# Per-half completion semaphores for the rotary exchange DMAs in the input projection

A Trainium2 kernel in raw Bass, reviewed for correctness before it was run.

## The reference

~~~python
import math
import jax, jax.numpy as jnp
from jax import lax
import numpy as np
D_MODEL = 1024
BATCH = 1
SEQ = 512
DEPTH = 1
N_HEADS_A = 8
HEAD_DIM_A = 64
N_IDX_HEADS = 16
IDX_DIM = 64
TOPK_MAX = 256
N_HEADS_B = 8
QK_NOPE_DIM = 64
QK_ROPE_DIM = 32
V_DIM_B = 64
Q_LORA = 384
KV_LORA = 256
D_MIX = N_HEADS_A * HEAD_DIM_A + N_HEADS_B * V_DIM_B
D_FF = 2816
ROPE_THETA = 10000.0
EPS = 1e-6
Q_BLOCK = 128
PROJ_SIZES = (
    N_HEADS_A * HEAD_DIM_A,
    HEAD_DIM_A,
    HEAD_DIM_A,
    N_IDX_HEADS * IDX_DIM,
    IDX_DIM,
    N_IDX_HEADS,
    Q_LORA,
    KV_LORA,
    QK_ROPE_DIM,
)
D_PROJ = sum(PROJ_SIZES)
def rmsnorm(x, g):
    xf = x.astype(jnp.float32)
    y = xf * lax.rsqrt(jnp.mean(xf * xf, axis=-1, keepdims=True) + EPS)
    return (y * g.astype(jnp.float32)).astype(x.dtype)
def swiglu(x, w_gate, w_up, w_down):
    return (jax.nn.silu(x @ w_gate) * (x @ w_up)) @ w_down
def rope_tables(seq_len, dim):
    pos = jnp.arange(seq_len, dtype=jnp.float32)
    inv_freq = ROPE_THETA ** (-jnp.arange(0, dim, 2, dtype=jnp.float32) / dim)
    ang = pos[:, None] * inv_freq[None, :]
    return jnp.cos(ang), jnp.sin(ang)
def apply_rope(x, cos, sin):
    shape = (cos.shape[0],) + (1,) * (x.ndim - 3) + (cos.shape[1],)
    c = cos.reshape(shape)
    s = sin.reshape(shape)
    xf = x.astype(jnp.float32)
    x1, x2 = jnp.split(xf, 2, axis=-1)
    return jnp.concatenate([x1 * c - x2 * s, x1 * s + x2 * c], axis=-1).astype(x.dtype)
def block_slice(a, start):
    return lax.dynamic_slice_in_dim(a, start, Q_BLOCK, axis=1)
def dsa_sparse_attention(q, k, v, q_idx, k_idx, w_idx):
    B, T = q.shape[0], q.shape[1]
    top_k = min(TOPK_MAX, T // 4)
    n_blocks = T // Q_BLOCK
    key_pos = jnp.arange(T)
    scale = HEAD_DIM_A ** -0.5
    idx_scale = (N_IDX_HEADS * IDX_DIM) ** -0.5
    def one_block(i):
        s0 = i * Q_BLOCK
        qb = block_slice(q, s0)
        qib = block_slice(q_idx, s0)
        wb = block_slice(w_idx, s0).astype(jnp.float32) * idx_scale
        qpos = s0 + jnp.arange(Q_BLOCK)
        causal = key_pos[None, :] <= qpos[:, None]
        idx_logits = jnp.einsum('bqhd,bsd->bqhs', qib, k_idx).astype(jnp.float32)
        score = jnp.einsum('bqh,bqhs->bqs', wb, jax.nn.relu(idx_logits))
        score = jnp.where(causal[None], score, -jnp.inf)
        _, sel = lax.top_k(score, top_k)
        valid = sel <= qpos[None, :, None]
        kg = jax.vmap(lambda kb, ib: kb[ib])(k, sel)
        vg = jax.vmap(lambda vb, ib: vb[ib])(v, sel)
        att = jnp.einsum('bqhd,bqkd->bqhk', qb, kg).astype(jnp.float32) * scale
        att = jnp.where(valid[:, :, None, :], att, -jnp.inf)
        p = jax.nn.softmax(att, axis=-1)
        return jnp.einsum('bqhk,bqkd->bqhd', p.astype(vg.dtype), vg)
    out = lax.map(one_block, jnp.arange(n_blocks))
    return jnp.moveaxis(out, 0, 1).reshape(B, T, N_HEADS_A * HEAD_DIM_A)
def mla_attention(c_q, c_kv, k_rope, g_q_lat, g_kv_lat, w_uq, w_ukv, cos_b, sin_b):
    B, T = c_q.shape[0], c_q.shape[1]
    n_blocks = T // Q_BLOCK
    key_pos = jnp.arange(T)
    scale = (QK_NOPE_DIM + QK_ROPE_DIM) ** -0.5
    q = (rmsnorm(c_q, g_q_lat) @ w_uq).reshape(B, T, N_HEADS_B, QK_NOPE_DIM + QK_ROPE_DIM)
    q_nope, q_pe = q[..., :QK_NOPE_DIM], q[..., QK_NOPE_DIM:]
    q_pe = apply_rope(q_pe, cos_b, sin_b)
    kv = (rmsnorm(c_kv, g_kv_lat) @ w_ukv).reshape(B, T, N_HEADS_B, QK_NOPE_DIM + V_DIM_B)
    k_nope, v = kv[..., :QK_NOPE_DIM], kv[..., QK_NOPE_DIM:]
    k_pe = apply_rope(k_rope, cos_b, sin_b)
    def one_block(i):
        s0 = i * Q_BLOCK
        qn = block_slice(q_nope, s0)
        qp = block_slice(q_pe, s0)
        qpos = s0 + jnp.arange(Q_BLOCK)
        causal = key_pos[None, :] <= qpos[:, None]
        s = (jnp.einsum('bqhd,bshd->bhqs', qn, k_nope)
             + jnp.einsum('bqhr,bsr->bhqs', qp, k_pe)).astype(jnp.float32) * scale
        s = jnp.where(causal[None, None], s, -jnp.inf)
        p = jax.nn.softmax(s, axis=-1)
        return jnp.einsum('bhqs,bshd->bqhd', p.astype(v.dtype), v)
    out = lax.map(one_block, jnp.arange(n_blocks))
    return jnp.moveaxis(out, 0, 1).reshape(B, T, N_HEADS_B * V_DIM_B)
def first_inputs(seed: int = 0) -> dict:
    key = jax.random.key(seed)
    ks = jax.random.split(key, 20)
    def w(k, shape, fan_in):
        return jax.random.normal(k, shape, jnp.float32) * (fan_in ** -0.5)
    def gain(k, shape):
        return 1.0 + 0.1 * jax.random.normal(k, shape, jnp.float32)
    L = DEPTH
    return {
        "x": jax.random.normal(ks[0], (BATCH, SEQ, D_MODEL), jnp.float32),
        "g_ffn1": gain(ks[1], (L, D_MODEL)),
        "w1_gate": w(ks[2], (L, D_MODEL, D_FF), D_MODEL),
        "w1_up": w(ks[3], (L, D_MODEL, D_FF), D_MODEL),
        "w1_down": w(ks[4], (L, D_FF, D_MODEL), D_FF),
        "g_mix": gain(ks[5], (L, D_MODEL)),
        "w_in": w(ks[6], (L, D_MODEL, D_PROJ), D_MODEL),
        "g_q_lat": gain(ks[7], (L, Q_LORA)),
        "g_kv_lat": gain(ks[8], (L, KV_LORA)),
        "w_uq": w(ks[9], (L, Q_LORA, N_HEADS_B * (QK_NOPE_DIM + QK_ROPE_DIM)), Q_LORA),
        "w_ukv": w(ks[10], (L, KV_LORA, N_HEADS_B * (QK_NOPE_DIM + V_DIM_B)), KV_LORA),
        "w_out": w(ks[11], (L, D_MIX, D_MODEL), D_MIX),
        "g_ffn2": gain(ks[12], (L, D_MODEL)),
        "w2_gate": w(ks[13], (L, D_MODEL, D_FF), D_MODEL),
        "w2_up": w(ks[14], (L, D_MODEL, D_FF), D_MODEL),
        "w2_down": w(ks[15], (L, D_FF, D_MODEL), D_FF),
        "g_final": gain(ks[16], (D_MODEL,)),
    }
def first_block(x, g_ffn1, w1_gate, w1_up, w1_down, g_mix, w_in, g_q_lat, g_kv_lat,
              w_uq, w_ukv, w_out, g_ffn2, w2_gate, w2_up, w2_down, g_final):
    B, T, _ = x.shape
    cos_a, sin_a = rope_tables(T, HEAD_DIM_A)
    cos_i, sin_i = rope_tables(T, IDX_DIM)
    cos_b, sin_b = rope_tables(T, QK_ROPE_DIM)
    split_points = [int(v) for v in np.cumsum(PROJ_SIZES)[:-1]]
    for l in range(DEPTH):
        x = x + 0.5 * swiglu(rmsnorm(x, g_ffn1[l]), w1_gate[l], w1_up[l], w1_down[l])
        h = rmsnorm(x, g_mix[l])
        p = h @ w_in[l]
        qa, ka, va, qi, ki, wi, cq, ckv, kr = jnp.split(p, split_points, axis=-1)
        qa = apply_rope(qa.reshape(B, T, N_HEADS_A, HEAD_DIM_A), cos_a, sin_a)
        ka = apply_rope(ka, cos_a, sin_a)
        qi = apply_rope(qi.reshape(B, T, N_IDX_HEADS, IDX_DIM), cos_i, sin_i)
        ki = apply_rope(ki, cos_i, sin_i)
        out_a = dsa_sparse_attention(qa, ka, va, qi, ki, wi)
        out_b = mla_attention(cq, ckv, kr, g_q_lat[l], g_kv_lat[l], w_uq[l], w_ukv[l], cos_b, sin_b)
        x = x + jnp.concatenate([out_a, out_b], axis=-1) @ w_out[l]
        x = x + 0.5 * swiglu(rmsnorm(x, g_ffn2[l]), w2_gate[l], w2_up[l], w2_down[l])
    return rmsnorm(x, g_final)
CTX_LEN = 256
GRID_W = 64
D_CONV = 1024
CONV_W = 3
N_Q_HEADS = 8
N_KV_HEADS = 2
HEAD_DIM = 128
GROUP = N_Q_HEADS // N_KV_HEADS
N_MOD = 9
Q_W = N_Q_HEADS * HEAD_DIM
KV_W = N_KV_HEADS * HEAD_DIM
PIECE_WIDTHS = (D_CONV, D_CONV, D_CONV, Q_W, KV_W, KV_W, 2 * D_MODEL)
D_IN = int(sum(PIECE_WIDTHS))
SPLITS = tuple(int(s) for s in np.cumsum(PIECE_WIDTHS)[:-1])
def rms_norm(x, g):
    xf = x.astype(jnp.float32)
    y = xf * lax.rsqrt(jnp.mean(xf * xf, axis=-1, keepdims=True) + EPS)
    return (y * g.astype(jnp.float32)).astype(x.dtype)
def modulate(h, shift, scale):
    return h * (1.0 + scale) + shift
def swiglu_2(h, w_in, w_out):
    a, b = jnp.split(h @ w_in, 2, axis=-1)
    return (jax.nn.silu(a) * b) @ w_out
def axial_rope_tables(n_tokens):
    rows = n_tokens // GRID_W
    row = jnp.repeat(jnp.arange(rows), GRID_W).astype(jnp.float32)
    col = jnp.tile(jnp.arange(GRID_W), rows).astype(jnp.float32)
    n_freq = HEAD_DIM // 4
    inv = ROPE_THETA ** (-jnp.arange(n_freq, dtype=jnp.float32) / n_freq)
    ang = jnp.stack([row[:, None] * inv, col[:, None] * inv], axis=1)
    return jnp.cos(ang), jnp.sin(ang)
def apply_axial_rope(x, cos, sin):
    xs = x.reshape(x.shape[:3] + (2, 2, HEAD_DIM // 4))
    x1, x2 = xs[..., 0, :], xs[..., 1, :]
    c = cos[None, :, None].astype(x.dtype)
    s = sin[None, :, None].astype(x.dtype)
    out = jnp.stack([x1 * c - x2 * s, x2 * c + x1 * s], axis=-2)
    return out.reshape(x.shape)
def short_conv(u, w):
    L = u.shape[1]
    pad = CONV_W // 2
    up = jnp.pad(u, ((0, 0), (pad, pad), (0, 0)))
    y = up[:, 0:L] * w[0]
    for j in range(1, CONV_W):
        y = y + up[:, j:j + L] * w[j]
    return y
def conv_branch(bg, cg, vc, conv_w):
    return bg * short_conv(cg * vc, conv_w)
def gqa_attend(q, k, v):
    s = jnp.einsum('btkgd,blkd->bkgtl', q, k, preferred_element_type=jnp.float32) * (HEAD_DIM ** -0.5)
    p = jax.nn.softmax(s, axis=-1).astype(v.dtype)
    return jnp.einsum('bkgtl,blkd->btkgd', p, v)
def latent_attention(q_lat, k_all, v_all):
    B, S = q_lat.shape[:2]
    nblk = S // Q_BLOCK
    qb = q_lat.reshape(B, nblk, Q_BLOCK, N_KV_HEADS, GROUP, HEAD_DIM).swapaxes(0, 1)
    ob = lax.map(lambda qi: gqa_attend(qi, k_all, v_all), qb)
    return ob.swapaxes(0, 1).reshape(B, S, Q_W)
def split_heads(q, k, v, q_g, k_g):
    B, L = q.shape[:2]
    q = rms_norm(q.reshape(B, L, N_Q_HEADS, HEAD_DIM), q_g)
    k = rms_norm(k.reshape(B, L, N_KV_HEADS, HEAD_DIM), k_g)
    v = v.reshape(B, L, N_KV_HEADS, HEAD_DIM)
    return q, k, v
def merge_branches(y_conv, o_attn, gate_logits, w_bc, w_ba, w_out):
    g_conv, g_attn = jnp.split(jax.nn.sigmoid(gate_logits), 2, axis=-1)
    return (g_conv * (y_conv @ w_bc) + g_attn * (o_attn @ w_ba)) @ w_out
def second_inputs(seed: int = 0) -> dict:
    key = jax.random.key(seed)
    ks = jax.random.split(key, 24)
    def nrm(k, shape, scale):
        return jax.random.normal(k, shape, jnp.float32) * scale
    def gain(k, shape):
        return 1.0 + 0.1 * jax.random.normal(k, shape, jnp.float32)
    L = DEPTH
    return {
        "x": nrm(ks[0], (BATCH, SEQ, D_MODEL), 1.0),
        "c": nrm(ks[1], (BATCH, D_MODEL), 1.0),
        "ctx": nrm(ks[2], (BATCH, CTX_LEN, D_MODEL), 1.0),
        "c_ctx": nrm(ks[3], (D_MODEL,), 1.0),
        "w_mod": nrm(ks[4], (L, D_MODEL, N_MOD * D_MODEL), 0.5 * D_MODEL ** -0.5),
        "b_mod": nrm(ks[5], (L, N_MOD * D_MODEL), 0.02),
        "norm1_g": gain(ks[6], (L, D_MODEL)),
        "norm2_g": gain(ks[7], (L, D_MODEL)),
        "norm3_g": gain(ks[8], (L, D_MODEL)),
        "ffn1_w_in": nrm(ks[9], (L, D_MODEL, 2 * D_FF), D_MODEL ** -0.5),
        "ffn1_w_out": nrm(ks[10], (L, D_FF, D_MODEL), D_FF ** -0.5),
        "w_in": nrm(ks[11], (L, D_MODEL, D_IN), D_MODEL ** -0.5),
        "conv_w": nrm(ks[12], (L, CONV_W, D_CONV), CONV_W ** -0.5),
        "q_norm_g": gain(ks[13], (L, HEAD_DIM)),
        "k_norm_g": gain(ks[14], (L, HEAD_DIM)),
        "w_branch_conv": nrm(ks[15], (L, D_CONV, D_MODEL), D_CONV ** -0.5),
        "w_branch_attn": nrm(ks[16], (L, Q_W, D_MODEL), Q_W ** -0.5),
        "w_out": nrm(ks[17], (L, D_MODEL, D_MODEL), D_MODEL ** -0.5),
        "ffn2_w_in": nrm(ks[18], (L, D_MODEL, 2 * D_FF), D_MODEL ** -0.5),
        "ffn2_w_out": nrm(ks[19], (L, D_FF, D_MODEL), D_FF ** -0.5),
        "final_g": gain(ks[20], (D_MODEL,)),
    }
def second_block(x, c, ctx, c_ctx, w_mod, b_mod, norm1_g, norm2_g, norm3_g,
              ffn1_w_in, ffn1_w_out, w_in, conv_w, q_norm_g, k_norm_g,
              w_branch_conv, w_branch_attn, w_out, ffn2_w_in, ffn2_w_out, final_g):
    B, S, _ = x.shape
    cos, sin = axial_rope_tables(S)
    cx = ctx
    for layer in range(DEPTH):
        last = layer == DEPTH - 1
        mod_lat = (jax.nn.silu(c) @ w_mod[layer] + b_mod[layer])[:, None, :]
        mod_ctx = (jax.nn.silu(c_ctx) @ w_mod[layer] + b_mod[layer])[None, None, :]
        ml = jnp.split(mod_lat, N_MOD, axis=-1)
        mc = jnp.split(mod_ctx, N_MOD, axis=-1)
        x = x + 0.5 * ml[2] * swiglu_2(modulate(rms_norm(x, norm1_g[layer]), ml[0], ml[1]),
                                      ffn1_w_in[layer], ffn1_w_out[layer])
        cx = cx + 0.5 * mc[2] * swiglu_2(modulate(rms_norm(cx, norm1_g[layer]), mc[0], mc[1]),
                                        ffn1_w_in[layer], ffn1_w_out[layer])
        hx = modulate(rms_norm(x, norm2_g[layer]), ml[3], ml[4])
        hc = modulate(rms_norm(cx, norm2_g[layer]), mc[3], mc[4])
        bg_l, cg_l, vc_l, q_l, k_l, v_l, gt_l = jnp.split(hx @ w_in[layer], SPLITS, axis=-1)
        bg_c, cg_c, vc_c, q_c, k_c, v_c, gt_c = jnp.split(hc @ w_in[layer], SPLITS, axis=-1)
        y_conv_l = conv_branch(bg_l, cg_l, vc_l, conv_w[layer])
        q_l, k_l, v_l = split_heads(q_l, k_l, v_l, q_norm_g[layer], k_norm_g[layer])
        q_c, k_c, v_c = split_heads(q_c, k_c, v_c, q_norm_g[layer], k_norm_g[layer])
        q_l = apply_axial_rope(q_l, cos, sin)
        k_l = apply_axial_rope(k_l, cos, sin)
        k_all = jnp.concatenate([k_c, k_l], axis=1)
        v_all = jnp.concatenate([v_c, v_l], axis=1)
        o_l = latent_attention(q_l, k_all, v_all)
        x = x + ml[5] * merge_branches(y_conv_l, o_l, gt_l, w_branch_conv[layer],
                                       w_branch_attn[layer], w_out[layer])
        if not last:
            y_conv_c = conv_branch(bg_c, cg_c, vc_c, conv_w[layer])
            o_c = gqa_attend(q_c.reshape(B, cx.shape[1], N_KV_HEADS, GROUP, HEAD_DIM), k_c, v_c)
            o_c = o_c.reshape(B, cx.shape[1], Q_W)
            cx = cx + mc[5] * merge_branches(y_conv_c, o_c, gt_c, w_branch_conv[layer],
                                             w_branch_attn[layer], w_out[layer])
            cx = cx + 0.5 * mc[8] * swiglu_2(modulate(rms_norm(cx, norm3_g[layer]), mc[6], mc[7]),
                                            ffn2_w_in[layer], ffn2_w_out[layer])
        x = x + 0.5 * ml[8] * swiglu_2(modulate(rms_norm(x, norm3_g[layer]), ml[6], ml[7]),
                                      ffn2_w_in[layer], ffn2_w_out[layer])
    return rms_norm(x, final_g)
def setup_inputs(seed=0):
    out = dict(first_inputs(seed))
    for name, value in second_inputs(seed + 1).items():
        if name != "x":
            out[name + "_2"] = value
    return out
def reference(
    x, g_ffn1, w1_gate, w1_up, w1_down, g_mix, w_in, g_q_lat, g_kv_lat, w_uq, w_ukv, w_out,
    g_ffn2, w2_gate, w2_up, w2_down, g_final, c_2, ctx_2, c_ctx_2, w_mod_2, b_mod_2, norm1_g_2,
    norm2_g_2, norm3_g_2, ffn1_w_in_2, ffn1_w_out_2, w_in_2, conv_w_2, q_norm_g_2, k_norm_g_2,
    w_branch_conv_2, w_branch_attn_2, w_out_2, ffn2_w_in_2, ffn2_w_out_2, final_g_2,
):
    x = first_block(
        x, g_ffn1, w1_gate, w1_up, w1_down, g_mix, w_in, g_q_lat, g_kv_lat, w_uq, w_ukv, w_out,
        g_ffn2, w2_gate, w2_up, w2_down, g_final,
    )
    return second_block(
        x, c_2, ctx_2, c_ctx_2, w_mod_2, b_mod_2, norm1_g_2, norm2_g_2, norm3_g_2, ffn1_w_in_2,
        ffn1_w_out_2, w_in_2, conv_w_2, q_norm_g_2, k_norm_g_2, w_branch_conv_2,
        w_branch_attn_2, w_out_2, ffn2_w_in_2, ffn2_w_out_2, final_g_2,
    )
_drawn_inputs = setup_inputs
def setup_inputs(seed=0):
    import zlib
    import numpy as np
    out = dict(_drawn_inputs(seed))
    spreads = {}
    factors = {'g_q_lat': 5.279,
     'g_kv_lat': 3.717,
     'ctx_2': 8.0,
     'c_ctx_2': 3.475,
     'b_mod_2': 2.702,
     'norm1_g_2': 3.57,
     'norm3_g_2': 3.589,
     'q_norm_g_2': 8.0,
     'k_norm_g_2': 8.0}
    for name, (base, spread) in spreads.items():
        noise = np.random.default_rng([zlib.crc32(name.encode()), seed]).standard_normal(out[name].shape)
        drawn = base * np.exp(spread * noise) if base else spread * noise
        out[name] = __import__('jax').numpy.asarray(drawn.astype(out[name].dtype))
    for name, factor in factors.items():
        out[name] = (out[name] * factor).astype(out[name].dtype)
    return out
~~~

## The kernel before

This version failed with a semaphore race:

~~~text
SemaphoreRace: DVE (I-13558) waits for semaphore $150 rope_x >= 64, which can be met by SP (I-401) (incremented it to 16), SP (I-402) (incremented it to 32), SP (I-403) (incremented it to 48), SP (I-404) (incremented it to 64) and also by SP (I-406) (incremented it to 80), SP (I-407) (incremented it to 96), SP (I-408) (incremented it to 112), SP (I-409) (incremented it to 128): on hardware the wait may pass after either.
~~~

Parts that the change does not touch are left out, as marked.

~~~python
import concourse.bass as bass
from concourse import mybir
from contextlib import ExitStack
P = 128
F32 = mybir.dt.float32
F32R = mybir.dt.float32r
ACT = mybir.ActivationFunctionType
ALU = mybir.AluOpType
AX = mybir.AxisListType
ds = bass.ds
T, TC, D, DFF = 512, 256, 1024, 2816
KD = D // P
CHUNKS = (8, 8, 6)
HMAX = max(CHUNKS)
SLOT = 16 * P
EPS = 1e-6
NMOD = 9
NEG = -1e30
NT = T // P
HA, HB = 8, 8
HC, KVC, TK = 8, 2, T + TC
IDX_HEADS, TOPK = 16, 128
MOD_PAIRS = NMOD * KD // 2
BOTH = 5 * KD // 2 + 1
ZCOLS = 16 * BOTH + 8 * (MOD_PAIRS - BOTH)
W_IN_TILES = ([("qi", j, 640 + j * P) for j in range(8)] + [("misc", 0, None), ("kv", 0, 512)]
              + [("qa", j, j * P) for j in range(4)] + [("lat", j, 1744 + j * P) for j in range(5)])
MISC = ((1664, 64, 0), (2384, 32, 64), (1728, 16, 96))
assert sum(CHUNKS) * P == DFF
VEC = {}
_at = 0
# ... lines 32 to 36 left out
NVEC = _at
# ... lines 38 to 46 left out
def build(nc, inp, out):
    ctx = ExitStack()
    with ctx:
        def sb(name, shape, dt=F32, st=ctx):
            return st.enter_context(nc.sbuf_tensor(name, shape, dt))
        def sem(name):
            return ctx.enter_context(nc.semaphore(name))
        X = sb("X", [P, KD, T])
        xg = ExitStack()
        XG = sb("XG", [P, KD, T], F32, xg)
        xg.close()
        NH = sb("NH", [P, KD, T + TC], F32R)
        nf = ExitStack()
        NLF = sb("NLF", [P, KD, T + TC], F32, nf)
        nf.close()
        NL = sb("NL", [P, KD, T + TC], F32R)
        rr = ExitStack()
        RAWR = [sb(f"RAWR{s}", [P, SLOT], F32R, rr) for s in range(2)]
        rr.close()
        RAW = [sb(f"RAW{s}", [P, SLOT]) for s in range(2)]
        wf = ExitStack()
        WHF, WLF = [[sb(f"{x}{s}", [P, SLOT], F32, wf) for s in range(2)] for x in ("WHF", "WLF")]
        wf.close()
        WH = [sb(f"WH{s}", [P, SLOT], F32R) for s in range(2)]
        WL = [sb(f"WL{s}", [P, SLOT], F32R) for s in range(2)]
# ... lines 72 to 74 left out
        Z, FOLD = sb("Z", [P, ZCOLS]), sb("FOLD", [P, P])
        sr = ExitStack()
        SAR, VAR = sb("SAR", [P, 2, T + TC], F32R, sr), sb("VAR", [P, 2, T + TC], F32R, sr)
        sr.close()
        SA = sb("SA", [P, 2, T + TC])
        VA = sb("VA", [P, 2, T + TC])
        RB = sb("RB", [P, T])
        CV2 = sb("CV2", [P, KD, 2])
        MOD = sb("MOD", [P, NMOD * KD, 2])
        NM, DEN = sb("NM", [P, 4]), sb("DEN", [P, 4])
        GS = sb("GS", [P, 5, KD])
        HG = sb("HG", [P, 3, KD])
        RT = sb("RT", [P, 3 * NT])
        RF = sb("RF", [P, NT])
# ... lines 89 to 92 left out
        FS = sb("FS", [P, 3, T], F32, spare)
        spare.close()
        HH = sb("HH", [P, HMAX, T + TC], F32R, ff)
        CX = sb("CX", [P, KD, TC], F32, ff)
        HL = sb("HL", [P, HMAX, T + TC], F32R, ff)
        late = ExitStack()
        OUTB = sb("OUTB", [P, NT, D], F32, late)
        late.close()
        MW = [sb(f"MW{s}", [P, KD // 2, 2 * P], F32, ff) for s in range(2)]
        CXIN = sb("CXIN", [P, KD, TC], F32, ff)
        ff.close()
        ld = ExitStack()
        XIN = sb("XIN", [P, T // P, D], F32, ld)
        XSQ = sb("XSQ", [P, T // P, D], F32, ld)
        ld.close()
        st = ExitStack()
        QAR = sb("QAR", [P, 4, T], F32R, st)
        KAR, KAL = sb("KAR", [P, T], F32R, st), sb("KAL", [P, T], F32R, st)
        st.close()
        a1 = ExitStack()
        QA = sb("QA", [P, 4, T], F32, a1)
        KA = sb("KA", [P, T], F32, a1)
        KPE = sb("KPE", [P, T], F32, a1)
        VAP = sb("VAP", [P, NT, 2, P], F32, a1)
        BIAS = sb("BIAS", [P, NT - 1, T], F32, a1)
        CM = sb("CM", [P, T], F32, a1)
        TB = sb("TB", [P, 2, T], F32, a1)
        PERM = NLF[:, 0:2, T:T + TC].rearrange("p a (b c) -> p a b c", b=2)
        M8 = sb("M8", [P, 8], F32, a1)
        WI = sb("WI", [P, NT, IDX_HEADS], F32, a1)
        early = ExitStack()
        QIH = sb("QIH", [P, 8, T - P], F32R, early)
        KIH, KIL = sb("KIH", [P, T], F32R, early), sb("KIL", [P, T], F32R, early)
        CQ = sb("CQ", [P, 5, T], F32, early)
        TA = sb("TA", [P, 2, T], F32, early)
        early.close()
        PT = sb("PT", [P, NT * 8 * P], F32, a1)
        QB, KB = sb("QB", [P, 4, T], F32, a1), sb("KB", [P, 4, T], F32, a1)
        VB = sb("VB", [P, NT, HB, P], F32, a1)
        a1.close()
        a2 = ExitStack()
        M = sb("M", [P, KD, T], F32, a2)
        GA = sb("GA", [P, KD, T], F32, a2)
        conv = ExitStack()
        YH, YL = sb("YH", [P, KD, T], F32R, conv), sb("YL", [P, KD, T], F32R, conv)
        conv.close()
        mix = ExitStack()
        MH, ML = sb("MH", [P, KD, T], F32R, mix), sb("ML", [P, KD, T], F32R, mix)
        mix.close()
        QT = sb("QT", [P, HC, T], F32R, a2)
        KT = sb("KT", [P, KVC, TK], F32R, a2)
        V2 = sb("V2", [P, TK // P, KVC * P], F32, a2)
        PT2 = sb("PT2", [P, TK // P, 4, P], F32, a2)
        TX = sb("TX", [P, 2, T], F32, a2)
        RQ = sb("RQ", [P, HC * NT], F32, a2)
        a2.close()
        PS = ctx.enter_context(nc.psum_tensor("PS", [P, 8 * 512], F32))
        B = [PS[:, i * 512:(i + 1) * 512] for i in range(8)]
        G, U, CG, CU = (B[0], B[2]), (B[1], B[3]), (B[4], B[6]), (B[5], B[7])
        w_loaded = [sem(f"w_loaded{s}") for s in range(2)]
        w_hi, w_lo = sem("w_hi"), sem("w_lo")
        pe_done = sem("pe_done")
        psum_free = sem("psum_free")
        h_split = sem("h_split")
        gate_done = sem("gate_done")
        norm_sq, norm_mm, norm_rms = sem("norm_sq"), sem("norm_mm"), sem("norm_rms")
        norm_x, norm_hi, norm_lo, norm_acc = sem("norm_x"), sem("norm_hi"), sem("norm_lo"), sem("norm_acc")
        norm_dg, norm_bc = sem("norm_dg"), sem("norm_bc")
        half_mm, half_x = sem("half_mm"), sem("half_x")
        mod_loaded = [sem(f"mod_loaded{s}") for s in range(2)]
        mod_s, mod_z, mod_folded, mod_read = sem("mod_s"), sem("mod_z"), sem("mod_folded"), sem("mod_read")
        x_loaded = [sem(f"x_loaded{t}") for t in range(NT)]
        c_loaded, v_loaded = sem("c_loaded"), sem("v_loaded")
        tp_done, tp_out = sem("tp_done"), sem("tp_out")
        x_sq, x_rms = sem("x_sq"), sem("x_rms")
        first_loaded, first_hi, first_lo = sem("first_loaded"), sem("first_hi"), sem("first_lo")
        norm_lo2 = sem("norm_lo2")
        out_r = sem("out_r")
        xg_done, ot_done, ot_out, out_ready = sem("xg_done"), sem("ot_done"), sem("ot_out"), [sem(f"out_ready{t}") for t in range(NT)]
        rope_y, rope_mm, rope_out = sem("rope_y"), sem("rope_mm"), sem("rope_out")
        rope_x = sem("rope_x")
        lat_out = sem("lat_out")
        a_loaded = sem("a_loaded")
        ix_mm, ix_relu, ix_acc = sem("ix_mm"), sem("ix_relu"), sem("ix_acc")
        ix_hi, ix_split = sem("ix_hi"), sem("ix_split")
        v_zero, v_mm, v_out = sem("v_zero"), sem("v_mm"), sem("v_out")
        pj_rope, pj_y, pj_cos, pj_sw, pj_rot = (sem(f"pj_{c}") for c in ("rope", "y", "cos", "sw", "rot"))
        pj_key, pj_key_out, pj_query, pj_query_out = (sem(f"pj_{c}") for c in ("key", "key_out", "query", "query_out"))
        pe_query, pe_key, b_zero, px16 = [sem(f"pe_query{i}") for i in range(4)], sem("pe_key"), sem("b_zero"), sem("px16")
        at_s, at_m, at_e, at_r, at_t, at_c = (sem(f"at_{c}") for c in "smertc")
        at_p, at_h, at_o, at_d = sem("at_p"), sem("at_h"), sem("at_o"), sem("at_d")
        wo_part = sem("wo_part")
        at_q = sem("at_q")
        qa_hi, qa_lo, ka_hi, ka_lo, ka_done = (sem(c) for c in ("qa_hi", "qa_lo", "ka_hi", "ka_lo", "ka_done"))
        qa_out, qa_in, qa_back = sem("qa_out"), sem("qa_in"), sem("qa_back")
        conv_s = sem("conv_s")
        y_split, y_part = sem("y_split"), sem("y_part")
        ga_done = sem("ga_done")
        hn_sq, hn_mm, hn_rms, hn_z, hn_sw, hn_out = (sem(f"hn_{c}") for c in ("sq", "mm", "rms", "z", "sw", "out"))
        hk_sq, hk_mm, hk_rms, hk_z, hk_sw, hk_out = (sem(f"hk_{c}") for c in ("sq", "mm", "rms", "z", "sw", "out"))
        b_loaded = sem("b_loaded")
        w_part = sem("w_part")
        hn_hi, hn_split, hk_hi, hk_split = sem("hn_hi"), sem("hn_split"), sem("hk_hi"), sem("hk_split")
        v2_mm, v2_out = sem("v2_mm"), sem("v2_out")
        at2_s, at2_m, at2_e, at2_r, at2_t, at2_c = (sem(f"at2_{c}") for c in "smertc")
        at2_v, at2_h, at2_o = sem("at2_v"), sem("at2_h"), sem("at2_o")
        mix_s = sem("mix_s")
        ctx_loaded, ctx_tp, ctx_out = sem("ctx_loaded"), sem("ctx_tp"), sem("ctx_out")
        act_s, dve_s, pool_s, c2_s = sem("act_s"), sem("dve_s"), sem("pool_s"), sem("c2_s")
        out_s = sem("out_s")
        f_q, f_sq, f_acc, f_mm, f_rms, f_r = (sem(f"f_{c}") for c in ("q", "sq", "acc", "mm", "rms", "r"))
        f_bc, f_rb = sem("f_bc"), sem("f_rb")
        c_sq, c_rms = sem("c_sq"), sem("c_rms")
        def vec(name, k=0):
            return vecs[:, VEC[name][0] + k:VEC[name][0] + k + 1]
        dmas = []
        def plan(n, d=2):
            dmas.extend([d] * n)
            return len(dmas) - n
        def plan_ffn():
            return [(plan(c), plan(KD // 2)) for c in CHUNKS]
        def loaded(b0, u, i=0):
            return i * 32 + 16 * sum(dmas[(b0 + u) % 2:b0 + u + 1:2])
        ffn1 = plan_ffn()
        dmas[0] = 1
        w_in_b = [plan(1, 4 if j == 4 else 1 if j == 9 else 2) for j in range(10)][0]
        v_b, pj_b = plan(1), plan(2, 8)
        wo_b = plan(KD // 2)
        ffn2 = plan_ffn()
        ffn3 = plan_ffn()
        conv_b, bg_b, gc_b, ga_b = plan(KD), plan(KD // 2), plan(KD), plan(KD // 2)
        k_b, q_b, v2_b = plan(1), plan(HC // 2), plan(1)
        ba_b, wo2_b = plan(KD // 2), plan(KD // 2)
        ffn4 = plan_ffn()
        NB = len(dmas)
        NF = DFF // P
# ... lines 229 to 231 left out
        NCTX = 5 * KD
        MACC = RB[:, :].rearrange("p (v c) -> p v c", v=2)
# ... lines 234 to 248 left out
        MOD_EARLY = 16 * KD
        def mod(i, k, v):
            return MOD[:, ds(k + i * KD, 1), v:v + 1].rearrange("p a b -> p (a b)")
        MODULATED = (("norm1", 1, 0), ("norm1", 1, 1), ("norm2", 4, 0), ("norm2", 4, 1), ("norm3", 7, 0))
        HALVED = ((2, 0), (2, 1), (8, 0))
# ... lines 254 to 267 left out
        VF, SF = VA[:, :, :].rearrange("p a t -> p (a t)"), SA[:, :, :].rearrange("p a t -> p (a t)")
        norms = []
        class Norm:
            def __init__(self, src, n, tok, gain, dst=None, shift=None, ready=None, early=False, rows=False):
                self.src, self.n, self.tok, self.gain, self.dst, self.shift = src, n, tok, gain, dst, shift
                self.ready = ready
                self.base, self.no = sum(m.n for m in norms if m.applied), sum(not m.rows for m in norms)
                self.rows, self.sq = rows, sum(m.n for m in norms if not m.rows)
                self.applied = True
                self.early, self.sums = early, 0 if rows else 2 if early else n
                self.pooled = (3, 5, 7) if dst and not shift and n == KD else ()
                self.lo, self.lo2 = sum(m.n - len(m.pooled) for m in norms if m.dst), sum(len(m.pooled) for m in norms)
                self.mm, self.acc = sum(m.sums for m in norms), sum(m.n - 2 for m in norms if m.early)
                self.low = sum(m.n for m in norms if m.dst)
                self.cols = tok // P
                self.dg = sum(m.cols for m in norms)
                norms.append(self)
        def roots(m):
# ... lines 286 to 297 left out
        def squares(m, k):
# ... lines 299 to 302 left out
            if m.tok < T:
                return SA[:, k % 2, T:T + TC]
            return VA[:, 0, 0:m.tok] if m.early and k == 0 else SA[:, k % 2, 0:m.tok]
        def x_src(k):
            return X[:, k, :]
# ... lines 308 to 318 left out
        ITEMS = [items_of(n) for n in range(10)]
        ITEM0 = [sum(len(x) for x in ITEMS[:n]) for n in range(11)]
        COPIED = [[h for h, t in enumerate(W_IN_TILES[2 * n:2 * n + 2]) if t[0] != "lat"] for n in range(10)]
        COPY0 = [sum(len(x) for x in COPIED[:n]) for n in range(11)]
        ROPES = [x[0] == "rope" for found in ITEMS for x in found]
        TURNS = [not x for x in ROPES]
        def exchanged_of(half):
            return (SA, VA)[half][:, :, T:T + TC]
        def done_items(n, half):
            return ITEM0[n] + len([x for x in ITEMS[n] if x[1] <= half])
        def by_two(x):
            return x.rearrange("p (a t) -> p a t", a=2)
        UNITS = [("b", h, q) for h in range(HB) for q in range(NT)] + \
            [("a", h, q) for q in range(NT) for h in (*range(0, HA, 2), *range(1, HA, 2))]
        PER_GROUP = 8
        NG = len(UNITS) // PER_GROUP
# ... lines 335 to 363 left out
        INDEX = [(1, h) for h in range(IDX_HEADS)] + \
            [(3 - i % 2, 2 * hp + (i + i // 2) % 2) for hp in range(IDX_HEADS // 2) for i in range(4)]
        IN_W = {6: ((0, 1), (0, 6), (1, 1), (1, 4)), 7: ((0, 1), (0, 6), (1, 1), (1, 4)),
                8: ((0, 1), (0, 4), (1, 0), (1, 2), (1, 5)), 9: ((0, 1), (0, 5))}
        IX0 = {n: sum(2 * len(IN_W[m]) for m in IN_W if m < n) for n in range(6, 11)}
        N1 = IX0[10]
        IX_BANK = [(6, 7)[i % 2] if i < IX0[8] else (4, 5)[i % 2] if i >= IX0[9] else (6, 7, 4, 5)[(i - IX0[8]) % 4]
# ... lines 371 to 391 left out
        NORM_Q_AT = (2, 4, 6)
        LATE_ITEMS = (3, 5, 7)
        VALUES_AT = (N1 + 8, N1 + 8, N1 + 12, N1 + 14)
        SPLIT_PJ = N1 + 4
        ROPE_AT = N1 + 8
        SWAP_AT = N1 + 12
        AHEAD = 3
# ... lines 399 to 402 left out
        WO_AT = 34
        WO_SPLIT = (18, 20, 22, 24)
        PJ_SPLIT = (2, 4, 6, 8)
# ... lines 406 to 410 left out
        def p_slot2(u):
            return (VA, SA)[u % 4 // 2][:, u % 2, :]
        def stat(t, u):
            return t[:, u % 4:u % 4 + 1]
# ... lines 415 to 431 left out
        PJ_COLS = 3 * 3 * P + 4 * P
        PX16 = PERM[:, 0, 0, :]
        A_LOADS = 7
        TAILS = [ffn1[-1][1] + KD // 2 - 1, wo_b + KD // 2 - 1, ffn2[-1][1] + KD // 2 - 1, ffn3[-1][1] + KD // 2 - 1,
# ... lines 436 to 465 left out
        KR = PT2[:, :, :, :].rearrange("p s e q -> p (s e q)")
        KTF = KR[:, KVC * TK:2 * KVC * TK].rearrange("p (h t) -> p h t", h=KVC)
        def two(x):
            return x.rearrange("p (a t) -> p a t", a=2)
        def q_full(i):
            return (VA, SA)[i % 2][:, :, T:T + TC]
        def q_low(i):
            return RAWR[(1 - v2_b % 2, v2_b % 2)[i // 4]][:, (i % 4) * T:(i % 4 + 1) * T]
        def k_low(h):
            return NL[:, 3 * h:3 * h + 3, T:T + TC]
        MX = V2[:, 2:6, :].rearrange("p (a b) c -> p a (b c)", a=2)
        KXB = [(G, U)[h][k_b % 2] for h in range(KVC)]
        KCB = [B[5][:, h * TC:(h + 1) * TC] for h in range(KVC)]
# ... lines 479 to 486 left out
        SPLIT_AT = 19
# ... lines 488 to 497 left out
        PV_AT = ((0, 1), (2,), (3, 4), (5,))
        @block.sync
        def _(sp):
# ... lines 501 to 505 left out
                return w[k0 * P:(k0 + kn) * P, :].rearrange("(k p) n -> p k n", p=P)[:, :, ds(c0, n)]
            def mod_weights(t, c0):
                return weights(inp["w_mod_2"][0], t * (KD // 2), KD // 2, c0, 2 * P)
            def mods(b0, j, s, m0):
                if m0 is None:
                    return
                if b0 == 0 and isinstance(j, int) and j < 2:
                    if j == 1:
                        for t in range(2):
                            sp.dma_start(MW[t][:, :, :], mod_weights(t, 0)).then_inc(mod_loaded[t], 16)
                    return
                t = (s + b0) % 2
                if not (isinstance(j, int) and j + m0 < 2):
                    sp.wait_ge(mod_s, j * 8 + 8 * (m0 - 1))
                sp.dma_start(MW[t][:, :, :], mod_weights(t, j * P + (PAIR0[m0] * 2 * P - t * P)))\
                    .then_inc(mod_loaded[t], 16)
            def gate_up(b0, n, wg, cg, wu, cu, m0=None):
                for b, j, s, _ in stage(sp, b0, n):
                    wait(sp, w_lo, after(b, -1))
                    raw = RAW[s][:, :].rearrange("p (h k c) -> p h k c", h=2, k=KD)
                    sp.dma_start(raw[:, 0], weights(wg, 0, KD, j * P + cg, P))\
                        .then_inc(first_loaded if isinstance(b, int) and b == 0 else w_loaded[s], 16)
                    sp.dma_start(raw[:, 1], weights(wu, 0, KD, j * P + cu, P)).then_inc(w_loaded[s], 16)
                    mods(b0, j, s, m0)
            def pairs(b0, n, w, k0, kn, c0, straight=False, m0=None):
                for b, j, s, _ in stage(sp, b0, n, straight):
                    if b0 == ba_b and j < 2:
                        sp.wait_ge(at2_s, 16 * (j + 1))
                    wait(sp, w_lo, after(b, -1))
                    raw = RAW[s][:, 0:kn * 2 * P].rearrange("p (k c) -> p k c", k=kn)
                    h = kn // 2
                    sp.dma_start(raw[:, 0:h], weights(w, k0, h, j * (2 * P) + c0, 2 * P)).then_inc(w_loaded[s], 16)
                    sp.dma_start(raw[:, h:kn], weights(w, k0 + h, kn - h, j * (2 * P) + c0, 2 * P))\
                        .then_inc(w_loaded[s], 16)
                    mods(b0, j, s, m0)
            def ffn(stages, wg, cg, wu, cu, wd, last=False, name=None):
                k0, m0 = 0, M0.get(name)
                for c, (kn, (bg, bd)) in enumerate(zip(CHUNKS, stages)):
                    gate_up(bg, kn, wg, cg + k0 * P, wu, cu + k0 * P, m0)
                    m1 = None if m0 is None else m0 + kn
                    m1 = None if last_mods(name, c) == 1 else m1
                    pairs(bd, KD // 2, wd, k0, kn, 0, last and c == 2, m1)
                    m0 = None if m1 is None or last_mods(name, c) == 2 else m1 + KD // 2
                    k0 += kn
            ffn(ffn1, inp["w1_gate"][0], 0, inp["w1_up"][0], 0, inp["w1_down"][0], name="ffn1")
            w_in, w_uq, w_ukv = inp["w_in"][0], inp["w_uq"][0], inp["w_ukv"][0]
            def rope_exchanged(n):
                for half, y in enumerate(COPIED[n]):
                    if W_IN_TILES[2 * n + y][0] in ("qi", "qa"):
                        sp.wait_ge(rope_y, COPY0[n] + half + 1)
                        for r in range(0, P, 32):
                            sp.dma_start(exchanged_of(y)[r:r + 32],
                                         by_two(SA[r ^ 32:(r ^ 32) + 32, y, 0:T])).then_inc(rope_x, 16)
            for n in range(10):
                b = w_in_b + n
                s = b % 2
                if n >= 3:
                    rope_exchanged(n - 3)
                sp.wait_ge(w_lo, b - 1)
                raw = RAW[s][:, :].rearrange("p (h k c) -> p h k c", h=2, k=KD)
                for half, (name, j, c) in enumerate(W_IN_TILES[2 * n:2 * n + 2]):
                    for c0, width, at in (MISC if name == "misc" else ((c, P, 0),)):
                        sp.dma_start(raw[:, half, :, at:at + width],
                                     w_in[:, c0:c0 + width].rearrange("(k p) n -> p k n", p=P)).then_inc(w_loaded[s], 16)
                if n == 1:
                    sp.wait_ge(pe_done, w_in_b)
                    sp.wait_ge(mod_s, 8 * M0["ffn2"])
                    sp.dma_start(TA[:, :, :], inp["rope64"]).then_inc(a_loaded, 16)
                    for j in range(4):
                        sp.dma_start(TB[32 * j:32 * j + 32, :, :], inp["rope96"][64:96]).then_inc(a_loaded, 16)
                    sp.dma_start(PERM, inp["perms"].rearrange("p (a b) c -> p a b c", a=2)).then_inc(a_loaded, 16)
                    sp.dma_start(CM[:, :], inp["causal"]).then_inc(a_loaded, 16)
            s = v_b % 2
            rope_exchanged(7)
            sp.wait_ge(w_lo, v_b - 1)
            for k in range(2):
                sp.dma_start(RAW[s][:, k * 512:(k + 1) * 512].rearrange("p (h c) -> p h c", h=HB),
                             w_ukv[k * P:(k + 1) * P].rearrange("p (h c) -> p h c", h=HB)[:, :, 64:128])\
                    .then_inc(w_loaded[s], 16)
            for n in range(2):
                b = pj_b + n
                s = b % 2
                rope_exchanged(8 + n)
                sp.wait_ge(w_lo, b - 1)
                for k in range(3):
                    rows = w_uq[k * P:(k + 1) * P, n * 384:(n + 1) * 384].rearrange("p (h c) -> p h c", h=4)
                    for c0, c1, at in ((64, 96, 256), (0, 64, 0)):
                        sp.dma_start(RAW[s][:, k * 384 + at:k * 384 + at + 4 * (c1 - c0)]
                                     .rearrange("p (h c) -> p h c", h=4), rows[:, :, c0:c1]).then_inc(w_loaded[s], 16)
                for k in range(2):
                    sp.dma_start(RAW[s][:, 1152 + k * 256:1408 + k * 256].rearrange("p (h c) -> p h c", h=4),
                                 w_ukv[k * P:(k + 1) * P].rearrange("p (h c) -> p h c", h=HB)[:, 4 * n:4 * n + 4, 0:64])\
                        .then_inc(w_loaded[s], 16)
            sp.wait_ge(norm_lo, norm_kv.lo + 2)
            for i in range(4):
                sp.dma_start(KB[rope_rows(i), i, :], KPE[64:96, :]).then_inc(pe_key, 16)
            def rotated(n, i):
                sp.dma_start(QB[rope_rows(i), i, :], rotated_of(n)[32 * i:32 * i + 32, :]).then_inc(pe_query[i], 16)
            pairs(wo_b, 1, inp["w_out"][0], 0, KD, 0, True)
            sp.wait_ge(pj_rot, 1)
            for i in range(4):
                rotated(0, i)
            for j in range(0, 4, 2):
                for i in (j, j + 1):
                    sp.wait_ge(qa_lo, i + 1)
# ... lines 611 to 660 left out
        def _(pe):
# ... lines 662 to 840 left out
            XS = [part(NH, NL, 0, T)]
            XCS = XS + [part(NH, NL, T, T + TC)]
            HS = [part(HH, HL, 0, T)]
            HCS = HS + [part(HH, HL, T, T + TC)]
# ... lines 845 to 860 left out
            def items(n, i0=0, i1=None):
                for i, (kind, half, _) in list(enumerate(ITEMS[n], ITEM0[n]))[i0:i1]:
                    y = COPY0[n] + COPIED[n].index(half)
                    if kind == "rope":
                        assert y % 2 == half
                        continue
                    src = SA[:, y % 2, 0:T]
                    pe.wait_ge(rope_y, y + 1)
                    if i >= 2:
# ... lines 870 to 1144 left out
            def key_sums():
                for i in range(2 * KVC):
# ... lines 1147 to 1151 left out
                    at = slice(0, T) if i < KVC else slice(T, T + TC)
                    pe.matmul(o, ones[:, :], SA[:, h, at], start=True, stop=True).then_inc(hk_mm, 1)
            def head_sums(n):
                for i in (2 * n, 2 * n + 1):
                    pe.wait_ge(hn_sq, i + 1)
                    for t in range(NT):
                        last = pe.matmul(B[4][:, i * NT + t:i * NT + t + 1], SA[:, i % 2, t * P:(t + 1) * P],
                                         ones[:, 0:1], start=True, stop=True)
                    last.then_inc(hn_mm, 1)
# ... lines 1161 to 1256 left out
        def _(act):
# ... lines 1258 to 1316 left out
            def gate_up(b0, n, tok, func=ACT.Silu, ahead=False, high=None):
                for b, j, s, at in stage(act, b0, n, high is not None, lead=2 if ahead else 0):
# ... lines 1319 to 1324 left out
                    if tok > T:
                        act.activation(SA[:, s, T:tok], CG[s][:, 0:tok - T], func)
                    act.activation(SA[:, s, 0:T], G[s][:, :], func).then_inc(gate_done, 1)
            def only_split(b0, n, also=None):
                for b, j, s, at in stage(act, b0, n, also is not None):
# ... lines 1330 to 1386 left out
            for n in range(10):
# ... lines 1388 to 1398 left out
                for i, half in enumerate(COPIED[n], COPY0[n]):
                    if i == COPY0[n]:
                        act.wait_ge(pe_done, b + 1)
                    if i >= 2:
                        done = [done_items(m, h) for m in range(10) for h in COPIED[m]]
                        act.wait_ge(rope_out, done[i - 2])
                    act.activation(SA[:, i % 2, 0:T], (G, U)[half][b % 2][:, :], ACT.Copy).then_inc(rope_y, 1)
                if n == 9:
                    norm_root(norm_q)
# ... lines 1408 to 1522 left out
            for h in range(KVC):
                act.activation(SA[:, h, 0:T], KXB[h], ACT.Square).then_inc(hk_sq, 1)
            for h in range(KVC):
                act.activation(SA[:, h, T:T + TC], KCB[h], ACT.Square).then_inc(hk_sq, 1)
            def q_high(i):
                act.wait_ge(hn_out, i + 1)
                act.activation(two(QT[:, i, :]), q_full(i), ACT.Copy).then_inc(hn_hi, 1)
            for b in range(q_b, v2_b):
# ... lines 1531 to 1540 left out
                for i in (2 * (b - q_b), 2 * (b - q_b) + 1):
                    if i >= 2:
                        act.wait_ge(hn_mm, i - 1)
                    act.activation(SA[:, i % 2, 0:T], q_bank(i), ACT.Square).then_inc(hn_sq, 1)
            def k_high(h):
                act.wait_ge(hk_out, h + 1)
# ... lines 1547 to 1604 left out
        def _(dve):
# ... lines 1606 to 1727 left out
            def gate_up(b0, n, tok, g0, h0, m0=None, low=None):
                for b, j, s, at in stage(dve, b0, n, low is not None, lead=2 if b0 in (ffn3[0][0], ffn2[0][0]) else 0):
# ... lines 1730 to 1746 left out
                    if tok > T:
                        dve.tensor_tensor(VA[:, s, T:tok], SA[:, s, T:tok], CU[s][:, 0:tok - T], ALU.mult)
                    dve.tensor_tensor(VA[:, s, 0:T], SA[:, s, 0:T], U[s][:, :], ALU.mult).then_inc(psum_free, 1)
                    mods_out(b0, j, s, m0)
            def down(b0, tok, by, by_ctx, straight=False, m0=None, also=None):
# ... lines 1752 to 1840 left out
                    dve.wait_ge(ix_acc, IDX_HEADS if q == 1 else len(INDEX))
                    acc = BIAS[:, q - 1, 0:(q + 1) * P]
                    for r in range(TOPK // 8):
                        own.inc(dve.max(M8[:, :], acc))
                        n = own.n
                        yield
                        dve.wait_ge(dve_s, n)
                        own.inc(dve.match_replace(acc, M8[:, :], acc, 3 * NEG * 1e7))
                        n = own.n
                        yield
                        dve.wait_ge(dve_s, n)
                    own.settle(dve, dve.tensor_scalar(acc, acc, 2 * NEG * 1e7, NEG, ALU.is_gt, ALU.mult))
            selection = select()
            def selected(n):
                for _ in range(n):
                    next(selection, None)
            for n in range(10):
                b = w_in_b + n
                s = b % 2
                if n == 0:
                    split(s, b)
                    dve.wait_ge(a_loaded, 16 * A_LOADS)
                    own.settle(dve, dve.memset(VAP[:, :, :, :], 0.0))
                for i in range(IX0.get(n, 0), IX0.get(n + 1, 0) if n in IN_W else 0):
                    index_sum(i)
                    if n >= 8:
                        selected(1)
                if n == 9:
                    norm_inverse(norm_q)
                    selected(4)
                dve.wait_ge(pe_done, b + 1)
                for i, half in enumerate(COPIED[n], COPY0[n]):
                    dve.wait_ge(rope_y, i + 1)
                for i, (kind, half, _) in enumerate(ITEMS[n], ITEM0[n]):
                    y = (G, U)[half][s]
                    if kind in ("rope", "twice"):
                        wait(dve, ix_split, split_of(n - 1, half) if n else None)
                    if kind == "rope":
                        own.settle(dve, dve.tensor_tensor(VA[:, half, 0:T], y[:, :], TA[:, 0, :], ALU.mult))
                    if kind == "kr":
                        own.settle(dve, dve.tensor_tensor(KPE[64:96, :], y[64:96, :], TB[64:96, 0, :], ALU.mult))
                for half, t in enumerate(W_IN_TILES[2 * n:2 * n + 2]):
                    if t[0] == "lat":
                        own.settle(dve, dve.tensor_copy(CQ[:, t[1], :], (G, U)[half][s][:, :]))
                        dve.sem_inc(lat_out, 1)
                dve.sem_inc(psum_free, 1)
                if n < 9:
                    split(1 - s, b + 1, SLOT // 2 if n >= 7 else SLOT)
                if n >= 8:
                    selected(3 if n == 8 else 2)
                for i, (kind, half, dst) in enumerate(ITEMS[n], ITEM0[n]):
                    if kind == "rope":
                        dve.wait_ge(rope_x, 64 * sum(ROPES[:i + 1]))
                    else:
                        dve.wait_ge(rope_mm, sum(TURNS[:i + 1]))
                    o = B[4 + i % 2]
                    if kind in ("wi", "va"):
                        turned = o[:, :].rearrange("p (t c) -> p t c", c=P)
                    if kind == "wi":
                        ins = dve.tensor_scalar(WI[:, :, :], turned[:, :, 96:96 + IDX_HEADS],
                                                float(IDX_HEADS * 64) ** -0.5, None, ALU.mult)
                    elif kind == "va":
                        dve.tensor_copy(VAP[:, :, 0, 0:64], turned[:, :, 64:128])
                        ins = dve.tensor_copy(VAP[:, :, 1, 64:128], turned[:, :, 64:128])
                    else:
                        r, tab = (slice(64, 96), TB) if kind == "kr" else (slice(0, P), TA)
                        if kind == "twice":
                            own.settle(dve, dve.tensor_tensor(VA[:, half, 0:T], B[6 + i % 2][:, :], TA[:, 0, :], ALU.mult))
                        if kind == "rope":
                            ins = dve.tensor_tensor(by_two(RB[:, :]), exchanged_of(half), by_two(tab[:, 1, :]), ALU.mult)
                        else:
                            ins = dve.tensor_tensor(RB[r, :], o[r, :], tab[r, 1, :], ALU.mult)
                        own.settle(dve, ins)
                        a, d = (KPE[r, :], KPE[r, :]) if kind == "kr" else (VA[r, half, 0:T], dst)
                        ins = dve.tensor_tensor(d, a, RB[r, :], ALU.add)
                    ins.then_inc(rope_out, 1)
                    dve.wait_ge(rope_out, i + 1)
            norm_scaled(norm_q, 0)
            norm_scaled(norm_q, 1)
            norm_low(norm_q, 0)
            norm_scaled(norm_q, 2)
            norm_inverse(norm_kv)
            norm_low(norm_q, 1)
            norm_low(norm_q, 2)
            for n in range(N1, N1 + 2):
                index_sum(n)
            dve.wait_ge(norm_lo, norm_q.lo + 3)
            norm_apply(norm_kv)
            def rope_cos(n):
                dve.wait_ge(pj_y, n + 1)
                own.settle(dve, dve.tensor_tensor(RB[:, :], B[6][:, :], TB[:, 0, :], ALU.mult))
                dve.sem_inc(pj_cos, 1)
            def rope_sum(n):
                dve.wait_ge(pj_sw, n + 1)
                if n:
                    for i in range(4):
                        dve.wait_ge(pe_query[i], 16 * n)
                own.settle(dve, dve.tensor_tensor(rotated_of(n), swap_bank(n)[:, :], TB[:, 1, :], ALU.mult))
                dve.tensor_tensor(rotated_of(n), rotated_of(n), RB[:, :], ALU.add).then_inc(pj_rot, 1)
            for n in range(N1 + 2, len(INDEX)):
                if n == SPLIT_PJ:
                    split(v_b % 2, v_b, PJ_COLS)
                elif n == ROPE_AT + 2:
                    rope_cos(0)
                elif n == SWAP_AT + 2:
# ... lines 1946 to 1991 left out
            ROUNDS = TOPK // 8
# ... lines 1993 to 2036 left out
            for b, j, s, at in stage(dve, conv_b, KD):
                split(s, b)
                dve.wait_ge(gate_done, j + (G0["conv"] + 1))
                dve.wait_ge(conv_s, j * 3 + 1)
                dve.tensor_tensor(VA[:, s, 1:T + 1], SA[:, s, 0:T], U[s][:, :], ALU.mult).then_inc(psum_free, 1)
                dve.wait_ge(psum_free, b + 1)
                o = M[:, ds(j, 1), :].rearrange("p a t -> p (a t)")
# ... lines 2044 to 2069 left out
            for b, j, s, at in stage(dve, gc_b, KD):
                split(s, b)
                dve.wait_ge(gate_done, j + (G0["gc"] + 1))
                dve.wait_ge(pe_done, b + 1)
                dve.tensor_tensor(M[:, ds(j, 1), :].rearrange("p a t -> p (a t)"), SA[:, s, 0:T], U[s][:, :],
                                  ALU.mult).then_inc(psum_free, 1)
            for b, j, s, at in stage(dve, ga_b, KD // 2):
# ... lines 2077 to 2316 left out
def _constants():
# ... lines 2318 to 2324 left out
    rope64 = np.stack([np.tile(c, (4, 1)), np.concatenate([-s, s, -s, s])], 1)
# ... lines 2326 to 2347 left out
_WEIGHTS = ["x", "w1_gate", "w1_up", "w1_down", "w_in", "w_uq", "w_ukv", "w_out", "w2_gate", "w2_up", "w2_down",
            "ctx_2", "w_mod_2", "ffn1_w_in_2", "ffn1_w_out_2", "w_in_2", "w_branch_conv_2", "w_branch_attn_2", "w_out_2",
            "ffn2_w_in_2", "ffn2_w_out_2"]
_OUT = (1, 512, 1024)
def kernel(**inputs):
# ... lines 2353 to 2360 left out
    for name, a in given.items():
        arrays[f"in_{name}"] = a
        aps[name] = nc.dram_tensor(f"in_{name}", a.shape, mybir.dt.from_np(a.dtype), kind="ExternalInput").ap()
    out = nc.dram_tensor("out_0", _OUT, F32, kind="ExternalOutput").ap()
# ... lines 2365 to 2368 left out
~~~

## The change

The rotary embedding of the `qi` and `qa` tiles needs each tile with its 32-partition blocks exchanged. The sync engine makes this copy with four DMAs per tile, into a buffer that belongs to the tile's half. A single semaphore counted the DMAs of both halves, so a wait for one tile could be met by the other tile's completions. The change gives each half its own `rope_x` semaphore, increments the one of the tile's half, and has the vector engine wait for that half's count of exchanges.

~~~diff
--- before.py
+++ after.py
@@ -169,9 +169,9 @@
         norm_lo2 = sem("norm_lo2")
         out_r = sem("out_r")
         xg_done, ot_done, ot_out, out_ready = sem("xg_done"), sem("ot_done"), sem("ot_out"), [sem(f"out_ready{t}") for t in range(NT)]
         rope_y, rope_mm, rope_out = sem("rope_y"), sem("rope_mm"), sem("rope_out")
-        rope_x = sem("rope_x")
+        rope_x = [sem(f"rope_x{half}") for half in range(2)]
         lat_out = sem("lat_out")
         a_loaded = sem("a_loaded")
         ix_mm, ix_relu, ix_acc = sem("ix_mm"), sem("ix_relu"), sem("ix_acc")
         ix_hi, ix_split = sem("ix_hi"), sem("ix_split")
@@ -554,9 +554,9 @@
                     if W_IN_TILES[2 * n + y][0] in ("qi", "qa"):
                         sp.wait_ge(rope_y, COPY0[n] + half + 1)
                         for r in range(0, P, 32):
                             sp.dma_start(exchanged_of(y)[r:r + 32],
-                                         by_two(SA[r ^ 32:(r ^ 32) + 32, y, 0:T])).then_inc(rope_x, 16)
+                                         by_two(SA[r ^ 32:(r ^ 32) + 32, y, 0:T])).then_inc(rope_x[y], 16)
             for n in range(10):
                 b = w_in_b + n
                 s = b % 2
                 if n >= 3:
@@ -1889,9 +1889,9 @@
                 if n >= 8:
                     selected(3 if n == 8 else 2)
                 for i, (kind, half, dst) in enumerate(ITEMS[n], ITEM0[n]):
                     if kind == "rope":
-                        dve.wait_ge(rope_x, 64 * sum(ROPES[:i + 1]))
+                        dve.wait_ge(rope_x[half], 64 * sum(ROPES[:i + 1][half::2]))
                     else:
                         dve.wait_ge(rope_mm, sum(TURNS[:i + 1]))
                     o = B[4 + i % 2]
                     if kind in ("wi", "va"):
~~~

## The check

The check is the build for the chip, then a run in the instruction-level simulator with its race detector on. The run must end, and the outputs must be finite and agree with the reference within bounds. The ways it can end:

A. it passes
B. a data race: two accesses to the same memory (SBUF, PSUM or DRAM) that nothing orders, a PSUM bank conflict among them
C. a semaphore race: a wait that different increments can meet, or an increment or clear that is not ordered with a wait and can change what the wait sees
D. deadlock or hang: instructions wait on each other for ever, whether the build finds the cycle, the simulator stops, or the run times out
E. NaN or inf turns up in an output or on the way
F. wrong values: finite, but they differ from the reference by more than the check allows
G. a read of memory that was never written or still holds another tile's data, or an access out of bounds
H. the build refuses the kernel: no space, an operand or instruction that the hardware rules do not allow, or a check of the builder such as low-precision accumulation
I. the chip stops the program with an error

## The review, before the run

**Increments.** `rope_exchanged` issues four DMAs of 16 for each `qi` or `qa` tile, now on `rope_x[y]`. The tiles come at n = 0..3 (`qi`) and n = 5, 6 (`qa`), one per half. Each semaphore therefore reaches 64, 128, 192, 256, 320, 384. The required wait is 64 times the ordinal of the rope within its half.

**Order between groups of one half, n = 0..3.** The next group waits `rope_y`. That ACT copy waits `rope_out >= done[i - 2]`, and DVE raises `rope_out` after its `rope_x` wait. Two groups of one half cannot be in flight together, so the reported ambiguity is gone here. The same chain protects `SA[:, y, 0:T]` against overwriting while a DMA reads it, and protects the exchanged buffer against refilling while DVE reads it.

**The wait count.** `64 * sum(ROPES[:i + 1][half::2])` takes every second entry of the flat item list. This equals "ropes of this half" only while the parity of item index i equals the half. For i = 0..7 it does: i = 6 gives 4 for half 0, and i = 7 gives 4 for half 1.

**The n = 4 items.** `items_of` is not shown, but its contents follow from the rest.
- The `misc` tile holds ki at 0..63, kr at 64..95 and wi at 96..111. That gives one "twice", one "kr" and one "wi".
- The `kv` tile holds ka and va. That gives one "twice" and one "va".
- ki and ka both need rotation and are not exchanged by DMA. `KIH` and `KA` span 128 partitions, so each is a "twice".

That makes five items, at indices 8..12. The `qa` ropes then sit at 13, 14, 15, 16, with parity reversed.

| item | n, half | slice | wait | needed |
|---|---|---|---|---|
| 13 | 5, 0 | 0,2,..,12 → 4 | 256 | 320 |
| 14 | 5, 1 | 1,3,..,13 → 5 | 320 | 320 |
| 15 | 6, 0 | 0,2,..,14 → 5 | 320 | 384 |
| 16 | 6, 1 | 1,3,..,15 → 6 | 384 | 384 |

At item 13 the wait on `rope_x[0]` asks for 256, which DVE already saw at item 6. DVE then reads `exchanged_of(0)`, that is `SA[:, :, T:T+TC]`, in the multiply by `tab[1]`. Nothing orders this after the four DMAs of n = 5.

The `rope_y` waits order only the ACT copy, not the DMA. The wait for half 1 at item 14 comes later and concerns other DMAs. The Trainium skill's DMA page says that DMAs on one queue do not complete in order. This is a read against an unordered DMA write whichever runs first in simulated time.

**Consequences further on.** Item 13 still raises `rope_out`, which releases the ACT copy into `SA[:, 0, 0:T]` while the n = 5 DMAs may still read it. At item 15 the wait asks for 320 where 384 is needed. It comes after the unordered read at item 13.

**Deadlock.** DVE splits `b + 1` before its rope wait, so SP gets through its `w_lo` waits and reaches `rope_exchanged(n)`. No wait exceeds its supply. Safe.

**Shapes.** The `r ^ 32` block exchange and `by_two` views match `[32, 2, 256]`. Safe.

**Semaphore supply.** About 150 are declared. `rope_x` was the 51st and had number 150, so the last is about 249, below 256. It is tight, and any that `Block` takes are not counted.

**Numerics and uninitialised reads.** The buffer has been written by n = 3, so a premature read gets stale finite data.

Least trust: the `[half::2]` slice from n = 5 on.

A 6%, B 73%, C 11%, D 2%, E 0%, F 3%, G 1%, H 4%, I 0%

Forecast: B

## The result

The version failed with a data race.

~~~text
RaceCondition: Single-core race (core 0)
READ(SA) without proper synchronization with prior op WRITE(SA) that updates rope_x0 to 272, but this READ only waited on rope_x0 >= 256. The prior op is SDMA packets on HWDGE queue of SP (qSPDynamicHW) engines 0,1,2,3,4,5,6,7,8,9,10,11,12,13,14,15 (#161 on engine 0).
Prior Instruction I-458 :  SP DMACopy wait:S[rope_y]>=11 out=[dt.float32@SA_set+512:[[1536, 32], [768, 2], [1, 256]]] in=[dt.float32@SA_set+49152:[[1536, 32], [256, 2], [1, 256]]] queue=qSPDynamicHW mode=Copy oob_is_err=True cce_op=AluOpType.bypass single_packet=False ant_dge_precooked=False  update:S[rope_x0]+=16
Current Instruction I-13682 : DVE TensorTensor wait:S[rope_x0]>=256 out=[dt.float32@RB_set:[[512, 128], [1, 512]]] in=[dt.float32@SA_set+512:[[1536, 128], [768, 2], [1, 256]], dt.float32@TA_set+512:[[1024, 128], [1, 512]]] op=AluOpType.mult  update:S[dve_s]++1
~~~

## The repair

A later version passed the same check. Against the failing version:

~~~diff
--- before.py
+++ after.py
@@ -320,18 +320,20 @@
         ITEM0 = [sum(len(x) for x in ITEMS[:n]) for n in range(11)]
         COPIED = [[h for h, t in enumerate(W_IN_TILES[2 * n:2 * n + 2]) if t[0] != "lat"] for n in range(10)]
         COPY0 = [sum(len(x) for x in COPIED[:n]) for n in range(11)]
         ROPES = [x[0] == "rope" for found in ITEMS for x in found]
         TURNS = [not x for x in ROPES]
         def exchanged_of(half):
             return (SA, VA)[half][:, :, T:T + TC]
         def done_items(n, half):
             return ITEM0[n] + len([x for x in ITEMS[n] if x[1] <= half])
+        def rope_turn(i, half):
+            return len([x for x in sum(ITEMS, [])[:i + 1] if x[0] == "rope" and x[1] == half])
         def by_two(x):
             return x.rearrange("p (a t) -> p a t", a=2)
         UNITS = [("b", h, q) for h in range(HB) for q in range(NT)] + \
             [("a", h, q) for q in range(NT) for h in (*range(0, HA, 2), *range(1, HA, 2))]
         PER_GROUP = 8
         NG = len(UNITS) // PER_GROUP
         def q_scores(u):
             kind, h, q = UNITS[u]
             keys = (q + 1) * P
@@ -1884,19 +1886,19 @@
                         own.settle(dve, dve.tensor_copy(CQ[:, t[1], :], (G, U)[half][s][:, :]))
                         dve.sem_inc(lat_out, 1)
                 dve.sem_inc(psum_free, 1)
                 if n < 9:
                     split(1 - s, b + 1, SLOT // 2 if n >= 7 else SLOT)
                 if n >= 8:
                     selected(3 if n == 8 else 2)
                 for i, (kind, half, dst) in enumerate(ITEMS[n], ITEM0[n]):
                     if kind == "rope":
-                        dve.wait_ge(rope_x[half], 64 * sum(ROPES[:i + 1][half::2]))
+                        dve.wait_ge(rope_x[half], 64 * rope_turn(i, half))
                     else:
                         dve.wait_ge(rope_mm, sum(TURNS[:i + 1]))
                     o = B[4 + i % 2]
                     if kind in ("wi", "va"):
                         turned = o[:, :].rearrange("p (t c) -> p t c", c=P)
                     if kind == "wi":
                         ins = dve.tensor_scalar(WI[:, :, :], turned[:, :, 96:96 + IDX_HEADS],
                                                 float(IDX_HEADS * 64) ** -0.5, None, ALU.mult)
                     elif kind == "va":
~~~

## Which parts matter

Each of these was run through the same check:

- only the part of the repair at lines 329 to 329 (from `def by_two(x):`) of the failing version: failed with a data race, as before

## Why

**What the wait has to count.** Each `qi` or `qa` tile costs four DMAs of 16 on `rope_x[y]`, so a rope item of one half needs 64 times its ordinal among the ropes of that half. Half 0 has `qi` at n = 0 to 3 and `qa` at n = 5 and 6, and needs 64, 128, 192, 256, 320, 384.

**What the line counts.** `dve.wait_ge(rope_x[half], 64 * sum(ROPES[:i + 1][half::2]))` takes every second entry of a list indexed by item number. That selects "ropes of this half" only while the parity of the item number equals the half. It does so for items 0 to 7, the eight `qi` ropes. The items of n = 4 follow, and an odd number of them flips the parity for the `qa` ropes. With five items there, the `qa` ropes are items 13 to 16.

| item | n, half | wait | needed |
|---|---|---|---|
| 13 | 5, 0 | 256 | 320 |
| 14 | 5, 1 | 320 | 320 |
| 15 | 6, 0 | 320 | 384 |
| 16 | 6, 1 | 384 | 384 |

For half 1 the slice counts half-0 entries at the end and reaches the right number by chance. For half 0 it is one group short both times.

**The message.** The DMA waits `rope_y` >= 11. That is `COPY0[5] + 0 + 1`, because n = 0 to 4 copy two tiles each. So it belongs to n = 5, half 0. Its output starts at partition 0 and its input at partition 32, so it is the r = 0 block, and it takes `rope_x0` from 256 to 272. The reader is the DVE multiply that writes `RB` from `SA` at column 512, which is `exchanged_of(0)`, with the second table of `TA`.

That reader waits only for 256, the value left by n = 3. The n = 3 read also waits for 256, but it lies before this write through `rope_out` and `rope_y`, so the racing read is the one at n = 5. DVE's `rope_y` waits cover the ACT copy, not the DMA that reads the copy. Nothing orders the four exchanges before the read.

**The repair.** The line `dve.wait_ge(rope_x[half], 64 * rope_turn(i, half))` removes the fault. `rope_turn` filters the flat item list by kind and by half, whatever lies between, so that the wait is for 320 at item 13 and for 384 at item 15. The read then follows all four DMAs of its own group.

The definition alone was run and failed with a data race as before; nothing calls it. It is needed only because the wait uses it. The wait line without the definition was not run.

This is a cure. The wait now names the completions that the read depends on. Two groups of one half also cannot overlap on one semaphore. The next group waits for an ACT copy that waits `rope_out >= done[i - 2]`, and that count is raised after DVE's own wait for the previous group.

The split into two semaphores stays in the repaired version, and that version passes. So the earlier semaphore race was removed by the split, and the data race came from the new count. The old `sum(ROPES[:i + 1])` held no assumption about parity.

**Not settled.** `items_of` is left out, so five items at n = 4 is an inference; the message shows only that the number is odd. The message says nothing of the second short wait, at item 15. Whether the simulated read held stale values is not shown.

## On a chip

It could do harm: DVE would multiply an earlier tile's exchanged values, or a mix of old and new, into a `qa` tile, with finite results and no error. This rests on the code, where nothing ties the read to the DMAs, and on the Trainium skill's page "DMA: Bandwidth & Descriptors", by which data is known to have landed only at the full completion count. Whether DVE would in fact arrive first on a chip was not run.

## The review in hindsight

The forecast was right, and for the reported reason. The deciding step was to ask when the slice means what it should: "only while the parity of item index i equals the half". The review then derived the items of n = 4 from the `misc` and `kv` tiles, although `items_of` is left out, and wrote out the waits. Its row for item 13, a wait for 256 where 320 is needed, agrees with the message: a wait for 256 against a write that brings `rope_x0` to 272.

It also put the unordered read at item 13 ahead of the short wait at item 15, by code order. That second fault was not tested by any run.

The exact count of five items is confirmed only in parity. The doubt about the supply of semaphores is closed by the runs: both this version and the repaired one, with the same declarations, got past the build.

## What to carry to other kernels

When one semaphore is split into several, recompute every wait as the sum of the increments on that particular semaphore up to and including those that the wait needs, and do it for the last trips as well as the first. Count by filtering on the property that selects the semaphore; a stride of two through a mixed list loses its meaning once an odd number of other items comes between. Two of the four `qa` waits here were right by accident, so checking half 1 alone would not have found the fault. On a semaphore that only counts up, a wait for a value that the engine has already waited for orders nothing new.
